# Window-attention tail: a new buffer for the last value block, the mLSTM-half gain/split work moved earlier, and the residual reload reordered

A Trainium2 kernel in raw Bass, reviewed for correctness before it was run.

## The reference

~~~python
import jax, jax.numpy as jnp
from jax import lax
import numpy as np
D_MODEL = 1024
BATCH = 1
SEQ = 1024
DEPTH = 1
DEC_BATCH = 8
DEC_SEQ = 8
PAST_LEN = 1024
PAGE_SIZE = 128
HEAD_DIM = 64
N_ATT_HEADS = 8
ATT_WIDTH = N_ATT_HEADS * HEAD_DIM
N_ML_HEADS = 8
ML_WIDTH = N_ML_HEADS * HEAD_DIM
DIL_GROUPS = ((128, 1), (512, 4), (2048, 16))
W_MAX = max(w for w, _ in DIL_GROUPS)
ML_CHUNK = 64
CONV_W = 4
N_MEM = 256
N_X_HEADS = 4
X_HEAD_DIM = D_MODEL // N_X_HEADS
D_FF = -(-8 * D_MODEL // (3 * 256)) * 256
RMS_EPS = 1e-6
NEG_INIT = -1e30
PROJ_SPLITS = (ATT_WIDTH, ATT_WIDTH, ATT_WIDTH, 2 * ML_WIDTH, ML_WIDTH, ML_WIDTH, N_ML_HEADS, N_ML_HEADS)
N_IN = sum(PROJ_SPLITS)
kernel_name = 'hybrid_dilated_attn_mlstm_decoder_step'
def rmsnorm(x, g):
    xf = x.astype(jnp.float32)
    y = xf * lax.rsqrt(jnp.mean(xf * xf, axis=-1, keepdims=True) + RMS_EPS)
    return (y * g.astype(jnp.float32)).astype(x.dtype)
def heads(t, n):
    return t.reshape(t.shape[:-1] + (n, t.shape[-1] // n))
def split_proj(z):
    parts, o = [], 0
    for w in PROJ_SPLITS:
        parts.append(z[..., o:o + w])
        o += w
    return parts
def alibi_slopes(n):
    return jnp.exp2(-8.0 * (jnp.arange(n, dtype=jnp.float32) + 1.0) / n)
def dilated_prompt(q, k, v, window, dil, slopes):
    B, S, H, Dh = q.shape
    band = window // dil
    L = S // dil
    nb = -(-L // band)
    Lp = nb * band
    def to_res(t):
        t = t.reshape(B, L, dil, H, Dh).transpose(0, 2, 1, 3, 4).reshape(B * dil, L, H, Dh)
        t = jnp.pad(t, ((0, 0), (0, Lp - L), (0, 0), (0, 0)))
        return t.reshape(B * dil, nb, band, H, Dh)
    def with_prev(t):
        prev = jnp.pad(t, ((0, 0), (1, 0), (0, 0), (0, 0), (0, 0)))[:, :-1]
        return jnp.concatenate([prev, t], axis=2)
    qb = to_res(q)
    ke, ve = with_prev(to_res(k)), with_prev(to_res(v))
    s = jnp.einsum('bnqhd,bnkhd->bnhqk', qb, ke).astype(jnp.float32) * (Dh ** -0.5)
    qi = jnp.arange(band)[:, None]
    kj = jnp.arange(2 * band)[None, :]
    delta = band + qi - kj
    key_m = (jnp.arange(nb)[:, None, None] - 1) * band + kj[None]
    valid = ((delta >= 0) & (delta <= band))[None] & (key_m >= 0)
    bias = -slopes[:, None, None] * (delta * dil).astype(jnp.float32)[None]
    s = jnp.where(valid[None, :, None], s + bias[None, None], -jnp.inf)
    lse = jax.nn.logsumexp(s, axis=-1)
    p = jnp.exp(s - lse[..., None])
    o = jnp.einsum('bnhqk,bnkhd->bnqhd', p.astype(v.dtype), ve).astype(jnp.float32)
    def from_res(t):
        t = t.reshape((B, dil, Lp) + t.shape[3:])[:, :, :L]
        t = jnp.moveaxis(t, 1, 2)
        return t.reshape((B, S) + t.shape[3:])
    return from_res(o), from_res(lse.transpose(0, 1, 3, 2))
def dilated_sample(q, kk, vv, wb, window, dil, slopes):
    T, Dh = q.shape[1], q.shape[3]
    n_keys = window // dil + 1
    kidx = jnp.arange(n_keys)
    idx = wb + jnp.arange(T)[:, None] - kidx[None, :] * dil
    valid = idx >= 0
    idx_c = jnp.clip(idx, 0)
    kg = jnp.take(kk, idx_c, axis=1)
    vg = jnp.take(vv, idx_c, axis=1)
    s = jnp.einsum('bthd,btkhd->bthk', q, kg).astype(jnp.float32) * (Dh ** -0.5)
    bias = -slopes[:, None] * (kidx * dil).astype(jnp.float32)[None]
    s = jnp.where(valid[None, :, None, :], s + bias[None, None], -jnp.inf)
    lse = jax.nn.logsumexp(s, axis=-1)
    p = jnp.exp(s - lse[..., None])
    o = jnp.einsum('bthk,btkhd->bthd', p.astype(vv.dtype), vg).astype(jnp.float32)
    return o, lse
def combine_groups(outs, lses):
    w = jax.nn.softmax(jnp.stack(lses), axis=0)
    return jnp.einsum('gbth,gbthd->bthd', w, jnp.stack(outs))
def causal_conv(xp, w, b):
    T = xp.shape[1] - CONV_W + 1
    out = b.astype(xp.dtype)
    for j in range(CONV_W):
        out = out + xp[:, j:j + T] * w[j].astype(xp.dtype)
    return out
def mlstm_inputs(qk_conv, mv, mi, mf, b_ig, b_fg):
    qk = jax.nn.silu(qk_conv.astype(jnp.float32))
    q = heads(qk[..., :ML_WIDTH], N_ML_HEADS)
    k = heads(qk[..., ML_WIDTH:], N_ML_HEADS) * (HEAD_DIM ** -0.5)
    v = heads(mv.astype(jnp.float32), N_ML_HEADS)
    ig = mi.astype(jnp.float32) + b_ig.astype(jnp.float32)
    lf = jax.nn.log_sigmoid(mf.astype(jnp.float32) + b_fg.astype(jnp.float32))
    return q, k, v, ig, lf
def mlstm_chunk(carry, xs):
    C, n, m = carry
    q, k, v, ig, lf = xs
    L = q.shape[1]
    b = jnp.cumsum(lf, axis=1)
    causal = jnp.tril(jnp.ones((L, L), dtype=bool))
    log_d = b[:, :, None, :] - b[:, None, :, :] + ig[:, None, :, :]
    log_d = jnp.where(causal[None, :, :, None], log_d, -jnp.inf)
    log_inter = b + m[:, None, :]
    m_t = jnp.maximum(log_inter, jnp.max(log_d, axis=2))
    d_w = jnp.exp(log_d - m_t[:, :, None, :])
    inter_w = jnp.exp(log_inter - m_t)
    a = jnp.einsum('bthd,bshd->btsh', q, k) * d_w
    num = jnp.einsum('btsh,bshd->bthd', a, v) + inter_w[..., None] * jnp.einsum('bthk,bhkv->bthv', q, C)
    den = jnp.sum(a, axis=2) + inter_w * jnp.einsum('bthk,bhk->bth', q, n)
    h = num / jnp.maximum(jnp.abs(den), jnp.exp(-m_t))[..., None]
    m_new = m_t[:, -1]
    w_s = jnp.exp(b[:, -1:, :] - b + ig - m_new[:, None, :])
    decay = jnp.exp(b[:, -1] + m - m_new)
    C_new = decay[..., None, None] * C + jnp.einsum('bsh,bshk,bshv->bhkv', w_s, k, v)
    n_new = decay[..., None] * n + jnp.einsum('bsh,bshk->bhk', w_s, k)
    return (C_new, n_new, m_new), h
def merge_mixers(att, ml_h, mo, p, dtype):
    B, T = att.shape[:2]
    att = att.reshape(B, T, ATT_WIDTH).astype(dtype)
    ml = (jax.nn.sigmoid(mo.astype(jnp.float32) + p['b_og'].astype(jnp.float32)) * ml_h).astype(dtype)
    cat = jnp.concatenate([rmsnorm(att, p['g_attn_out']), rmsnorm(ml, p['g_mlstm_out'])], axis=-1)
    return cat @ p['w_out']
def cross_attn(hn, mem_k, mem_v, w_cq, w_co):
    B, T, _ = hn.shape
    q = heads(hn @ w_cq, N_X_HEADS)
    s = jnp.einsum('bthd,bmhd->bhtm', q, mem_k.astype(q.dtype)).astype(jnp.float32) * (X_HEAD_DIM ** -0.5)
    pr = jax.nn.softmax(s, axis=-1).astype(hn.dtype)
    o = jnp.einsum('bhtm,bmhd->bthd', pr, mem_v.astype(hn.dtype)).reshape(B, T, N_X_HEADS * X_HEAD_DIM)
    return o @ w_co
def tail(h1, mem_k, mem_v, p):
    h2 = h1 + cross_attn(rmsnorm(h1, p['g_cross']), mem_k, mem_v, p['w_cq'], p['w_co'])
    hn = rmsnorm(h2, p['g_ffn'])
    return h2 + (jax.nn.silu(hn @ p['w_gate']) * (hn @ p['w_up'])) @ p['w_down']
def prompt_layer(x, mem, p):
    B, S, _ = x.shape
    z = rmsnorm(x, p['g_mix']) @ p['w_in']
    aq, ak, av, qk_pre, mv, mo, mi, mf = split_proj(z)
    aq, ak, av = heads(aq, N_ATT_HEADS), heads(ak, N_ATT_HEADS), heads(av, N_ATT_HEADS)
    slopes = alibi_slopes(N_ATT_HEADS)
    outs, lses = [], []
    for window, dil in DIL_GROUPS:
        o, l = dilated_prompt(aq, ak, av, window, dil, slopes)
        outs.append(o)
        lses.append(l)
    att = combine_groups(outs, lses)
    xp = jnp.pad(qk_pre, ((0, 0), (CONV_W - 1, 0), (0, 0)))
    q, k, v, ig, lf = mlstm_inputs(causal_conv(xp, p['conv_w'], p['conv_b']), mv, mi, mf, p['b_ig'], p['b_fg'])
    nc = S // ML_CHUNK
    def to_chunks(t):
        return jnp.moveaxis(t.reshape((B, nc, ML_CHUNK) + t.shape[2:]), 1, 0)
    init = (jnp.zeros((B, N_ML_HEADS, HEAD_DIM, HEAD_DIM), jnp.float32),
            jnp.zeros((B, N_ML_HEADS, HEAD_DIM), jnp.float32),
            jnp.full((B, N_ML_HEADS), NEG_INIT, jnp.float32))
    (C, n, m), hs = lax.scan(mlstm_chunk, init, (to_chunks(q), to_chunks(k), to_chunks(v), to_chunks(ig), to_chunks(lf)))
    ml_h = jnp.moveaxis(hs, 0, 1).reshape(B, S, ML_WIDTH)
    h1 = x + merge_mixers(att, ml_h, mo, p, x.dtype)
    mem_n = rmsnorm(mem, p['g_mem'])
    mem_k = heads(mem_n @ p['w_ck'], N_X_HEADS)
    mem_v = heads(mem_n @ p['w_cv'], N_X_HEADS)
    h = tail(h1, mem_k, mem_v, p)
    keep = min(W_MAX, S)
    return h, (ak[:, S - keep:], av[:, S - keep:], xp[:, -(CONV_W - 1):], C, n, m, mem_k, mem_v)
def sample_layer(x, win_k, win_v, mem_k, mem_v, conv_buf, C0, n0, m0, p):
    B, T, _ = x.shape
    z = rmsnorm(x, p['g_mix']) @ p['w_in']
    aq, ak, av, qk_pre, mv, mo, mi, mf = split_proj(z)
    aq, ak, av = heads(aq, N_ATT_HEADS), heads(ak, N_ATT_HEADS), heads(av, N_ATT_HEADS)
    wb = win_k.shape[1]
    kk = jnp.concatenate([win_k.astype(ak.dtype), ak], axis=1)
    vv = jnp.concatenate([win_v.astype(av.dtype), av], axis=1)
    slopes = alibi_slopes(N_ATT_HEADS)
    outs, lses = [], []
    for window, dil in DIL_GROUPS:
        o, l = dilated_sample(aq, kk, vv, wb, window, dil, slopes)
        outs.append(o)
        lses.append(l)
    att = combine_groups(outs, lses)
    xp = jnp.concatenate([conv_buf.astype(qk_pre.dtype), qk_pre], axis=1)
    q, k, v, ig, lf = mlstm_inputs(causal_conv(xp, p['conv_w'], p['conv_b']), mv, mi, mf, p['b_ig'], p['b_fg'])
    carry = (C0.astype(jnp.float32), n0.astype(jnp.float32), m0.astype(jnp.float32))
    (C, n, m), hch = mlstm_chunk(carry, (q, k, v, ig, lf))
    ml_h = hch.reshape(B, T, ML_WIDTH)
    h1 = x + merge_mixers(att, ml_h, mo, p, x.dtype)
    h = tail(h1, mem_k, mem_v, p)
    keep = min(W_MAX, kk.shape[1])
    return h, (kk[:, kk.shape[1] - keep:], vv[:, vv.shape[1] - keep:], xp[:, -(CONV_W - 1):], C, n, m)
def setup_inputs(seed: int = 0) -> dict:
    key = jax.random.key(seed)
    ks = jax.random.split(key, 40)
    f = jnp.float32
    def nrm(k, shape, scale):
        return jax.random.normal(k, shape, f) * scale
    def gain(k, n):
        return 1.0 + 0.02 * jax.random.normal(k, (n,), f)
    win_len = min(W_MAX, PAST_LEN)
    return {
        'x_prompt': nrm(ks[0], (BATCH, SEQ, D_MODEL), 1.0),
        'x_sample': nrm(ks[1], (DEC_BATCH, DEC_SEQ, D_MODEL), 1.0),
        'mem_prompt': nrm(ks[2], (BATCH, N_MEM, D_MODEL), 1.0),
        'cache_win_k': nrm(ks[3], (DEC_BATCH, win_len, N_ATT_HEADS, HEAD_DIM), 1.0),
        'cache_win_v': nrm(ks[4], (DEC_BATCH, win_len, N_ATT_HEADS, HEAD_DIM), 1.0),
        'cache_mem_k': nrm(ks[5], (DEC_BATCH, N_MEM, N_X_HEADS, X_HEAD_DIM), 1.0),
        'cache_mem_v': nrm(ks[6], (DEC_BATCH, N_MEM, N_X_HEADS, X_HEAD_DIM), 1.0),
        'state_conv': nrm(ks[7], (DEC_BATCH, CONV_W - 1, 2 * ML_WIDTH), 1.0),
        'state_mlstm_C': nrm(ks[8], (DEC_BATCH, N_ML_HEADS, HEAD_DIM, HEAD_DIM), 0.1),
        'state_mlstm_n': nrm(ks[9], (DEC_BATCH, N_ML_HEADS, HEAD_DIM), 0.1),
        'state_mlstm_m': nrm(ks[10], (DEC_BATCH, N_ML_HEADS), 1.0),
        'g_mix': gain(ks[11], D_MODEL),
        'w_in': nrm(ks[12], (D_MODEL, N_IN), D_MODEL ** -0.5),
        'conv_w': nrm(ks[13], (CONV_W, 2 * ML_WIDTH), CONV_W ** -0.5),
        'conv_b': nrm(ks[14], (2 * ML_WIDTH,), 0.02),
        'b_ig': nrm(ks[15], (N_ML_HEADS,), 0.1),
        'b_fg': jnp.linspace(3.0, 6.0, N_ML_HEADS, dtype=f) + nrm(ks[16], (N_ML_HEADS,), 0.01),
        'b_og': nrm(ks[17], (ML_WIDTH,), 0.02),
        'g_attn_out': gain(ks[18], ATT_WIDTH),
        'g_mlstm_out': gain(ks[19], ML_WIDTH),
        'w_out': nrm(ks[20], (ATT_WIDTH + ML_WIDTH, D_MODEL), (ATT_WIDTH + ML_WIDTH) ** -0.5),
        'g_cross': gain(ks[21], D_MODEL),
        'g_mem': gain(ks[22], D_MODEL),
        'w_cq': nrm(ks[23], (D_MODEL, N_X_HEADS * X_HEAD_DIM), D_MODEL ** -0.5),
        'w_ck': nrm(ks[24], (D_MODEL, N_X_HEADS * X_HEAD_DIM), D_MODEL ** -0.5),
        'w_cv': nrm(ks[25], (D_MODEL, N_X_HEADS * X_HEAD_DIM), D_MODEL ** -0.5),
        'w_co': nrm(ks[26], (N_X_HEADS * X_HEAD_DIM, D_MODEL), (N_X_HEADS * X_HEAD_DIM) ** -0.5),
        'g_ffn': gain(ks[27], D_MODEL),
        'w_gate': nrm(ks[28], (D_MODEL, D_FF), D_MODEL ** -0.5),
        'w_up': nrm(ks[29], (D_MODEL, D_FF), D_MODEL ** -0.5),
        'w_down': nrm(ks[30], (D_FF, D_MODEL), D_FF ** -0.5),
        'g_final': gain(ks[31], D_MODEL),
    }
def reference(x_prompt, x_sample, mem_prompt, cache_win_k, cache_win_v, cache_mem_k, cache_mem_v,
              state_conv, state_mlstm_C, state_mlstm_n, state_mlstm_m,
              g_mix, w_in, conv_w, conv_b, b_ig, b_fg, b_og, g_attn_out, g_mlstm_out, w_out,
              g_cross, g_mem, w_cq, w_ck, w_cv, w_co, g_ffn, w_gate, w_up, w_down, g_final):
    p = dict(g_mix=g_mix, w_in=w_in, conv_w=conv_w, conv_b=conv_b, b_ig=b_ig, b_fg=b_fg, b_og=b_og,
             g_attn_out=g_attn_out, g_mlstm_out=g_mlstm_out, w_out=w_out, g_cross=g_cross, g_mem=g_mem,
             w_cq=w_cq, w_ck=w_ck, w_cv=w_cv, w_co=w_co, g_ffn=g_ffn, w_gate=w_gate, w_up=w_up, w_down=w_down)
    h_p, h_s = x_prompt, x_sample
    for _ in range(DEPTH):
        h_p, st_p = prompt_layer(h_p, mem_prompt, p)
        h_s, st_s = sample_layer(h_s, cache_win_k, cache_win_v, cache_mem_k, cache_mem_v,
                                 state_conv, state_mlstm_C, state_mlstm_n, state_mlstm_m, p)
    y_prompt = rmsnorm(h_p, g_final)
    y_sample = rmsnorm(h_s, g_final)
    win_k_p, win_v_p, conv_p, C_p, n_p, m_p, mem_k_p, mem_v_p = st_p
    win_k_s, win_v_s, conv_s, C_s, n_s, m_s = st_s
    return (y_prompt, y_sample, win_k_p, win_v_p, conv_p, C_p, n_p, m_p, mem_k_p, mem_v_p,
            win_k_s, win_v_s, conv_s, C_s, n_s, m_s)
_drawn_inputs = setup_inputs
def setup_inputs(seed=0):
    import zlib
    import numpy as np
    out = dict(_drawn_inputs(seed))
    spreads = {}
    factors = {'b_og': 8.0,
     'g_attn_out': 5.672,
     'g_mlstm_out': 5.506,
     'g_cross': 8.0,
     'g_mem': 2.829,
     'g_ffn': 5.596,
     'g_final': 2.899}
    for name, (base, spread) in spreads.items():
        noise = np.random.default_rng([zlib.crc32(name.encode()), seed]).standard_normal(out[name].shape)
        drawn = base * np.exp(spread * noise) if base else spread * noise
        out[name] = __import__('jax').numpy.asarray(drawn.astype(out[name].dtype))
    for name, factor in factors.items():
        out[name] = (out[name] * factor).astype(out[name].dtype)
    return out
~~~

## The kernel before

This version passed the check below.

Parts that the change does not touch are left out, as marked.

~~~python
from contextlib import ExitStack
import numpy as np
import concourse.bass as bass
from concourse import mybir
F32 = mybir.dt.float32
F32R = mybir.dt.float32r
ALU = mybir.AluOpType
ACT = mybir.ActivationFunctionType
AX_X = mybir.AxisListType.X
P = 128
D = 1024
KB = D // P
SEQ = 1024
DB, DT = 8, 8
NS = DB * DT
N = SEQ + NS
TT = 9
PAST = 1024
H, HD = 8, 64
NP = H // 2
AW = H * HD
NMEM, XH, XD = 256, 4, 256
FB = 22
FGROUPS = (6, 6, 6, 4)
D_FF = FB * P
EPS = 1e-6
NEG = -1e30
CHUNKS = ((0, 384), (384, 384), (768, 320))
NC = SEQ // P
G_MIX, G_CROSS, G_MEM, G_FFN, G_FINAL = 0, 8, 16, 24, 32
G_ATT, G_ML, CONV_W, CONV_B, B_OG, N_PAR = 40, 44, 48, 80, 88, 92
# ... lines 32 to 70 left out
def build(nc, A, O):
    with ExitStack() as ctx:
        def sem(name):
            return ctx.enter_context(nc.semaphore(name))
        PS = ctx.enter_context(nc.psum_tensor("psum", [P, 8, 512], F32))
        BASE = 16512
        AT = {"ident": 0, "ones": 128, "params_T": 256, "eps": 352, "small": 360, "sample_q_wide": 512,
# ... lines 78 to 82 left out
        HB = sb("wide", P, AT["end"] - AT["wide"])
        XT0 = sb("residual_T_first", P, KB * N, at=AT["wide"])
        BIG = KB * N
        XTF = sb("residual_T", P, KB * N, at=AT["wide"] + BIG + 4352)
        XHI, XLO = (sb(n, P, KB * N, dt=F32R) for n in ("x_hi", "x_lo"))
        XN = sb("work_1", P, KB * N, at=AT["x_hi"])
        XW = sb("work_2", P, KB * N, at=AT["x_lo"])
        WRT = sb("weights_work", P, 6144, at=AT["weights"])
        RAW = sb("weights_raw", P, 2 * KB * P, at=AT["weights"])
        WHI = sb("weights_hi", P, 2 * KB * P, at=AT["weights"] + 2 * KB * P, dt=F32R)
        WLO = sb("weights_lo", P, 2 * KB * P, at=AT["weights"] + 4 * KB * P, dt=F32R)
        GHI = sb("hidden_hi", P, 6 * N, at=AT["wide"], dt=F32R)
        GLO = sb("hidden_lo", P, 6 * N, at=AT["wide"] + 6 * N, dt=F32R)
        SC = sb("scratch", P, 4352)
        IDENT = sb("ident", P, P)
        ONES = sb("ones", P, P)
        PAR = sb("params_T", P, N_PAR)
        EPSC = sb("eps", P, 1)
        QX = sb("sample_q_wide", P, NP, DB, 32)
        KNEW = sb("sample_k_new", P, NP, NS)
        VNEW = sb("sample_v_new", NS, AW)
        SMALL = sb("small", P, 96)
        XT_DRAM = nc.dram_tensor("residual_T_dram", [P, KB * N], F32, kind="Internal").ap()
# ... lines 106 to 113 left out
        XT = cut(XTF, 0, KB, N)
# ... lines 115 to 140 left out
        class Chain:
            def __init__(self, eng, s):
                self.eng, self.sem, self.n, self.phase = eng, s, 0, 0
            def __call__(self, ins):
                self.n += 1
                ins.then_inc(self.sem, 1)
                self.eng.wait_ge(self.sem, self.n)
            def meet(self):
                self.phase += 1
                self.eng.drain().then_inc(phase_done, 1)
                self.eng.wait_ge(phase_done, 4 * self.phase)
        def w_view(w, c0=0, r0=0, nk=KB):
            return w[r0:r0 + nk * P, :].rearrange("(k p) n -> p k n", p=P)[:, :, c0:]
        def proj_load(sp, views, blocks, n0, nk=KB, start=0):
            m = len(views)
            for j in range(start, blocks):
# ... lines 157 to 159 left out
                sp.dma_start(raw[:, b % 2, 0:nk], views[j % m][:, :, (j // m) * P:(j // m + 1) * P]).then_inc(w_landed[b % 2], 16)
        def split_at(dve, b, nk=KB):
            w = b % 2
            dve.wait_ge(w_landed[w], 16 * (b // 2 + 1))
# ... lines 164 to 221 left out
        def add_square(dve, acc, k, cols, j0):
# ... lines 223 to 226 left out
            else:
                nc.vector.tensor_copy(acc[:, 0:cols], nsq[:, (j0 + k) % 2, 0:cols]).then_inc(sq_summed, 1)
        def high(src, hi, k, cols, gain):
            nc.scalar.activation(hi[:, k, 0:cols], src[:, k, 0:cols], ACT.Copy, scale=PAR[:, gain + k:gain + k + 1]).then_inc(n_high, 1)
        def low(dve, src, hi, lo, k, cols, gain, s0):
            dve.wait_ge(n_high, s0 + k + 1)
            nc.vector.scalar_tensor_tensor(out=lo[:, k, 0:cols], in0=src[:, k, 0:cols], scalar=PAR[:, gain + k:gain + k + 1],
                                           in1=hi[:, k, 0:cols].bitcast(F32), op0=ALU.mult, op1=ALU.subtract).then_inc(n_low, 1)
        HALF = SEQ // 2
        sums_taken, tail_ready = sem("sums_taken"), sem("sums_tail_ready")
        def sums_tensor(pe, acc, summed, sums):
            pe.wait_ge(summed, sums)
            for h in range(2):
                mm = nc.tensor.matmul(PS[:, 6 + h, :], ONES[:, :], acc[:, h * HALF:(h + 1) * HALF], start=True, stop=True)
            mm.then_inc(bcast_ready, 1)
        def sums_tail_tensor(pe, acc, n):
            pe.wait_ge(sums_taken, n + 1)
            nc.tensor.matmul(PS[:, 6, 0:NS], ONES[:, :], acc[:, SEQ:N], start=True, stop=True).then_inc(tail_ready, 1)
        def rnorm_scalar(act, r0, n, width=D):
            act.wait_ge(bcast_ready, r0 + 1)
            for h in range(2):
                last = nc.scalar.activation(nr[:, h * HALF:(h + 1) * HALF], PS[:, 6 + h, :], ACT.Ln, bias=EPSC[:, 0:1], scale=1.0 / width)
# ... lines 249 to 261 left out
        def lows(pe, s0):
            return lambda k: pe.wait_ge(n_low, s0 + k + 1)
        xs = cut(HB, BIG, TT, D)
        par_rows = cut(SC, 0, P)
# ... lines 266 to 301 left out
        cache_stored = sem("cache_stored")
        def cache_copy(eng, b, which):
            o, a = (("win_k_s", "cache_win_k"), ("win_v_s", "cache_win_v"))[which]
            eng.dma_start(O[o][b, 0:PAST].rearrange("(p r) h d -> p (r h d)", p=P),
# ... lines 306 to 311 left out
        SPARE = sb("spare", P, SEQ, at=AT["sample_q_wide"] + NP * DB * 32)
# ... lines 313 to 372 left out
        UNITS = [(p, qb) for p in range(NP) for qb in range(NC)]
        GROUPS = [(u, e, g) for u, (p, qb) in enumerate(UNITS) for e in range(2) for g in range((qb + 4) // 4)]
# ... lines 375 to 491 left out
        ATT_SUMS, CONV_X, ML_SUMS, MEM_SUMS = 1, 2, 3, 4
# ... lines 493 to 504 left out
        mv = cut(HB, BIG + 2 * NP * N, NP, N)
        sig_o = cat[:, NP:2 * NP, :]
        V1W = HD + 1
        WIDE = 96
        VPAD = 32
# ... lines 510 to 522 left out
        m_out, bgate = cut(gate_small, 32, DB + 1), cut(gate_small, 41, 2)
        ktok = cut(XW, 0, TT, AW)
        gate_w = cut(WRT, 5120, KB, P)
        g_raw = cut(SC, N, N)
        gb, rows4, gw = (cut(SC, j * N, N) for j in range(3))
        gf, gi, gm = (cut(HB, AW0 + j * N, N) for j in range(1, 4))
        gu = cut(XW, TT * AW, N)
        conv_acc = cut(SC, 0, N), cut(SC, 2 * N, N)
        conv_tail = SMALL[:, 72:96].rearrange("p (k j) -> p k j", k=KB)
# ... lines 532 to 566 left out
        def gates_tensor(pe):
            pe.wait_ge(gw_split, 1)
            products(0, (xhi, xlo), KB, CHUNKS).then_inc(gate_ready, 1)
        def gates_vector(dve):
            dve.wait_ge(gate_ready, 1)
# ... lines 572 to 615 left out
        def conv_weight(j, k):
            return PAR[:, CONV_W + 8 * j + k:CONV_W + 8 * j + k + 1]
        def conv_bias(k):
            return PAR[:, CONV_B + k:CONV_B + k + 1]
        def conv_block(dve, k):
            chain = chains["dve"]
# ... lines 622 to 658 left out
        BIASED, ROWS_MADE, ROWS_READY = 1, 2, 3
# ... lines 660 to 794 left out
        hout = cut(SC, 3592, H, HD)
        kw = cut(XW, TT * AW + N, AW)
        cst = cut(XN, ML0 + 3448, NP, 2 * V1W)
        den = SMALL[:, 16:24]
        rden = SMALL[:, 24:32]
        sample_c = cut(WRT, 0, DB, NP * 2 * V1W)
        q_mask = cut(HB, BIG + 2 * NP * N, DB, NP * NS)
        kwm = cut(SC, 2048, 2, AW)
        n_rows = cut(HB, BIG + 2 * NP * N + DB * NP * NS, P)
        n_stage = cut(HB, BIG + 2 * NP * N + 4096, 40)
# ... lines 805 to 809 left out
        def place(h):
            return 4 * (h % 2) + h // 2
        def scores_tensor(pe, c, n):
            t0 = c * P
# ... lines 814 to 881 left out
        def bank2(n, b, banks=2):
            return PS[0:n, b:b + banks, :].rearrange("p a (h t) -> p (a h) t", h=4)[:, :, 0:n]
        def chunk_weights(dve, c, n):
            dve.wait_ge(c_e, c + 1)
# ... lines 886 to 908 left out
        def chunk_place(dve, c, n, t0):
            dve.wait_ge(c_ht, c + 1)
            nc.vector.tensor_tensor(sig_o[:, :, t0:t0 + n], PS[:, 4, :].rearrange("p (j t) -> p j t", j=NP)[:, :, 0:n],
                                    sig_o[:, :, t0:t0 + n], ALU.mult).then_inc(c_cat, 1)
        def state_decay(state, c):
            for e in range(2):
# ... lines 915 to 1039 left out
        KT = PAST // P
        kc = cut(XW, 0, KT * AW), cut(XW, KT * AW, KT * AW), cut(HB, BIG + 2 * NP * N, KT * AW)
        kT = cut(HB, BIG, NP, PAST), cut(HB, BIG + 4096, NP, PAST)
        wo = cut(HB, BIG + 8192, 2, 2 * P)
        vc = cut(XN, 0, KT * AW), cut(XN, KT * AW, KT * AW), cut(WRT, 0, KT * AW)
        wl = cut(SC, 0, PAST + NS)
        wbias = cut(SC, PAST + NS, PAST)
# ... lines 1047 to 1051 left out
        wk_taken = [sem(f"wk_taken{i}") for i in range(2)]
        wk_turned, ws_ready, wl_ready, wp_ready, wp_turned, wp_taken, wo_ready, wo_taken, wl_free = (
            sem(n) for n in ("wk_turned", "ws_ready", "wl_ready", "wp_ready", "wp_turned", "wp_taken",
                             "wo_ready", "wo_taken", "wl_free"))
        def load_k(sp, b):
            if b >= 3:
                sp.wait_ge(wk_turned, NP * 2 * (b - 2))
            sp.dma_start(kc[b % 3].rearrange("p (t n) -> p t n", n=AW),
                         A["cache_win_k"][b].rearrange("(p t) h d -> p t (h d)", p=P)).then_inc(kc_landed[b % 3], 16)
        def win_load_first(sp):
            sp.wait_ge(phase_done, 4 * PH["sample"])
            load_k(sp, 1)
            load_k(sp, 2)
            sp.dma_start(wbias, A["sample_bias"]).then_inc(wb_landed, 16)
            sp.dma_start(wnew, A["sample_new_bias"]).then_inc(wb_landed, 16)
        def win_load(sp):
            load_k(sp, 3)
            sp.wait_ge(out_stored, 16 * mark["state"])
            load_v(sp, 1)
            load_v(sp, 2)
            for b in range(4, DB):
                load_k(sp, b)
        def load_v(eng, b):
            eng.dma_start(vc[b % 3].rearrange("p (t n) -> p t n", n=AW),
                          A["cache_win_v"][b].rearrange("(p t) h d -> p t (h d)", p=P)).then_inc(vc_landed[b % 3], 16)
        def win_tensor(pe):
            def turn_k(b, p):
                if p == 0:
                    pe.wait_ge(kc_landed[b % 3], 16 * (b // 3 + 1))
                kb = kc[b % 3].rearrange("p (t n) -> p t n", n=AW)
                for half in range(2):
                    if b or p:
                        pe.wait_ge(wk_taken[half], NP * b + p)
                    for j in range(4):
                        mm = nc.tensor.transpose(PS[:, half, j * P:(j + 1) * P], kb[:, 4 * half + j, p * P:(p + 1) * P],
                                                 IDENT[:, :])
                    mm.then_inc(wk_turned, 1)
            def scores(b):
                e, pair = b % 2, b // 2
                for half in range(2):
                    pe.wait_ge(wk_taken[half], NP * (b + 1))
                if e == 0 and pair:
                    pe.wait_ge(wl_ready, pair)
                k = kT[b % 2]
                for c, w in enumerate((512, 512, NS)):
# ... lines 1097 to 1105 left out
                    turn_k(b + 1, 3)
            def turn_p(pair):
                pe.wait_ge(wp_ready, pair + 1)
                for q in range(3):
                    n = 3 * pair + q
                    if n >= 2:
                        pe.wait_ge(wp_taken, n - 1)
                    if q < 2:
                        for j in range(4):
                            mm = nc.tensor.transpose(PS[:, 5 + n % 2, j * P:(j + 1) * P], wl[:, (4 * q + j) * P:(4 * q + j + 1) * P],
                                                     IDENT[:, :])
                    else:
                        mm = nc.tensor.transpose(PS[0:NS, 5 + n % 2, 0:P], wl[:, PAST:PAST + NS], IDENT[:, :])
                    mm.then_inc(wp_turned, 1)
            def values(pair):
                pe.wait_ge(wp_taken, 3 * pair + 3)
                if pair:
                    pe.wait_ge(wo_taken, pair)
                for e in range(2):
                    b = 2 * pair + e
                    pe.wait_ge(vc_landed[b % 3], 16 * (b // 3 + 1))
                    vb = vc[b % 3].rearrange("p (t n) -> p t n", n=AW)
                    for t in range(KT + 1):
                        for p in range(NP):
                            rows = slice(32 * p, 32 * p + 32)
                            w, v = (wpt[:, t, rows], vb[:, t, p * P:(p + 1) * P]) if t < KT else \
                                (wpt[0:NS, t, rows], VNEW[:, p * P:(p + 1) * P])
                            mm = nc.tensor.matmul(PS[rows, 7, e * P:(e + 1) * P], w, v, start=(t == 0), stop=(t == KT),
                                                  tile_position=(0, 32 * p))
                    mm.then_inc(wo_ready, 1)
            def turn_o(pair):
                pe.wait_ge(wv_taken, pair + 1)
                for e in range(2):
                    mm = nc.tensor.transpose(PS[:, 7, e * P:(e + 1) * P], wo[:, pair % 2, e * P:(e + 1) * P], IDENT[:, :])
                mm.then_inc(wo_turned, 1)
            for p in range(NP):
                turn_k(0, p)
            for b in range(DB):
                scores(b)
                if b >= 2:
                    (turn_p if b % 2 == 0 else values)(b // 2 - 1)
                if b >= 4 and b % 2 == 0:
                    turn_o(b // 2 - 2)
# ... lines 1149 to 1153 left out
        wv_taken, wo_turned = sem("wv_taken"), sem("wo_turned")
        def take_k(eng, half, b):
            for p in range(NP):
                eng.wait_ge(wk_turned, 2 * (NP * b + p) + half + 1)
                if p == 0 and b >= 2:
                    eng.wait_ge(ws_ready, b - 1)
                out, src = kT[b % 2][:, p, 512 * half:512 * half + 512], PS[:, half, :]
                ins = nc.vector.tensor_copy(out, src) if half else nc.scalar.activation(out, src, ACT.Copy)
                ins.then_inc(wk_taken[half], 1)
        def win_scalar(act):
            def take_p(pair):
                for q in range(3):
                    n = 3 * pair + q
                    act.wait_ge(wp_turned, n + 1)
                    if q == 0 and pair:
                        act.wait_ge(wo_ready, 2 * pair)
                    if q < 2:
                        last = nc.scalar.activation(wpt[:, 4 * q:4 * q + 4, :], PS[:, 5 + n % 2, :].rearrange("p (a b) -> p a b", a=4), ACT.Copy)
                    else:
                        last = nc.scalar.activation(wpt[0:NS, KT, :], PS[0:NS, 5 + n % 2, 0:P], ACT.Copy)
                    last.then_inc(wp_taken, 1)
            def take_values(pair):
                act.wait_ge(wo_ready, 2 * pair + 2)
                nc.scalar.activation(wo[:, pair % 2, :], PS[:, 7, 0:2 * P], ACT.Copy).then_inc(wv_taken, 1)
            take_k(act, 0, 0)
            for b in range(DB):
                if b + 1 < DB:
                    take_k(act, 0, b + 1)
                if b >= 4 and b % 2 == 0:
                    take_values(b // 2 - 2)
                if b % 2:
                    act.wait_ge(wl_ready, b // 2 + 1)
                    nc.scalar.activation(wl[:, :], wl[:, :], ACT.Exp, bias=negm[:, 0:1], scale=-1.0, accum_out=asum[:, 0:1]).then_inc(wl_free, 1)
                    if b >= 3:
                        act.wait_ge(wo_ready, b - 2)
                        load_v(act, b)
                        if b + 1 < DB:
                            act.wait_ge(wo_ready, b - 1)
                            load_v(act, b + 1)
                elif b:
                    take_p(b // 2 - 1)
            take_values(DB // 2 - 2)
            take_p(DB // 2 - 1)
            ml_rnorm_scalar(act)
            take_values(DB // 2 - 1)
        def win_vector(dve):
            chain = chains["dve"]
            def softmax(pair):
                dve.wait_ge(ws_ready, 2 * pair + 2)
                if pair:
                    dve.wait_ge(wp_turned, 3 * pair)
                else:
                    dve.wait_ge(wb_landed, 32)
                nc.vector.tensor_tensor_reduce(wl[:, 0:PAST], PS[:, 2:4, :].rearrange("p a b -> p (a b)"), wbias, -1.0, -3 * NEG,
                                               ALU.add, ALU.min, amax[:, 0:1])
                chain(nc.vector.tensor_tensor_reduce(wl[:, PAST:PAST + NS], PS[:, 4, 0:NS], wnew[:, pair * NS:(pair + 1) * NS],
                                                     -1.0, -3 * NEG, ALU.add, ALU.min, amax[:, 1:2]))
                nc.vector.tensor_tensor(negm[:, 0:1], amax[:, 0:1], amax[:, 1:2], ALU.min).then_inc(wl_ready, 1)
                dve.wait_ge(wl_free, pair + 1)
                chain(nc.vector.reciprocal(arec[:, 0:1], asum[:, 0:1]))
                nc.vector.tensor_scalar(wl[:, :], wl[:, :], arec[:, 0:1], None, ALU.mult).then_inc(wp_ready, 1)
            def output(pair):
                dve.wait_ge(wo_turned, pair + 1)
                for e in range(2):
                    b = 2 * pair + e
                    for r in range(2):
                        rows = slice(HD * r, HD * r + HD)
                        c0 = 16 * e + DT * r
                        src = PS[rows, 7, e * P:(e + 1) * P].rearrange("p (j c) -> p j c", j=NP)[:, :, c0:c0 + DT]
                        last = nc.vector.tensor_copy(cat[rows, 0:NP, SEQ + b * DT:SEQ + (b + 1) * DT], src)
                last.then_inc(wo_taken, 1)
            take_k(dve, 1, 0)
            for b in range(DB):
                if b + 1 < DB:
                    take_k(dve, 1, b + 1)
                if b % 2:
                    softmax(b // 2)
                elif b >= 4:
                    output(b // 2 - 2)
            output(DB // 2 - 2)
            output(DB // 2 - 1)
        ml_sums, ml_square = cut(WRT, 4160, N), cut(WRT, 4160 + N, N // 2)
        nr_ml, out_part = cut(HB, BIG, N), cut(HB, BIG + N, 2, N)
        att_tail_square = cut(SC, 0, NP, NS)
        att_tail_ready, ml_half_ready, ml_half_taken = (
            sem("att_tail_ready"), sem("ml_half_ready"), sem("ml_half_taken"))
        xt_back = [sem(f"xt_back{i}") for i in range(2)]
        def ml_squares_pool(pool):
            chain = chains["pool"]
            pool.wait_ge(out_stored, 16 * mark["state"])
            for t0 in (0, N // 2):
                acc = ml_sums[:, t0:t0 + N // 2]
                for k in range(NP):
                    x = sig_o[:, k, t0:t0 + N // 2]
                    if k == 0:
                        last = nc.gpsimd.tensor_tensor(acc, x, x, ALU.mult)
                    else:
                        chain(nc.gpsimd.tensor_tensor(ml_square, x, x, ALU.mult))
                        last = nc.gpsimd.tensor_tensor(acc, acc, ml_square, ALU.add)
                    if k + 1 < NP or t0 == 0:
                        chain(last)
            last.then_inc(pool_made, 1)
        def ml_sums_tensor(pe):
            pe.wait_ge(pool_made, ML_SUMS)
            for i, t0 in enumerate((0, HALF, SEQ)):
                w = min(HALF, N - t0)
                mm = nc.tensor.matmul(PS[:, 2 + i, 0:w], ONES[:, :], ml_sums[:, t0:t0 + w], start=True, stop=True)
            mm.then_inc(bcast_ready, 1)
        def ml_rnorm_scalar(act):
            act.wait_ge(bcast_ready, J["ml"][1] + 1)
            for i, t0 in enumerate((0, HALF, SEQ)):
                w = min(HALF, N - t0)
                last = nc.scalar.activation(nr_ml[:, t0:t0 + w], PS[:, 2 + i, 0:w], ACT.Ln, bias=EPSC[:, 0:1], scale=1.0 / AW)
            chains["act"](last)
            nc.scalar.activation(nr_ml, nr_ml, ACT.Exp, scale=-0.5).then_inc(rnorm_ready, 1)
        def att_tail_vector(dve):
            dve.wait_ge(wo_taken, DB // 2)
            x = cat[:, 0:NP, SEQ:N]
            chains["dve"](nc.vector.tensor_tensor(att_tail_square, x, x, ALU.mult))
            nc.vector.tensor_reduce(att_sums[:, SEQ:N], att_tail_square.rearrange("p k t -> p t k"), AX_X, ALU.add)\
                .then_inc(att_tail_ready, 1)
        def out_loads(sp):
            w = [w_view(A["w_out"])]
            sp.wait_ge(wo_ready, 6)
            proj_load(sp, w, 2, NB["out"])
            sp.wait_ge(xt_stored, 16)
            sp.wait_ge(out_stored, 16 * mark["state"])
            sp.wait_ge(ws_ready, DB)
            for j in (0, 1, 2, 4, 5, 6, 7, 3):
                if j == 3:
                    sp.wait_ge(wo_turned, DB // 2)
                sp.dma_start(XT[:, j, :], XT_DRAM[:, j * N:(j + 1) * N]).then_inc(xt_back[j // 4], 16)
            proj_load(sp, w, 3, NB["out"], start=2)
            mem_load(sp)
            proj_load(sp, w, 8, NB["out"], start=3)
        def out_tensor_halves(pe):
            n0 = NB["out"]
            pe.wait_ge(rnorm_ready, J["ml"][1] + 1)
            def ml_first(k):
                pe.wait_ge(n_low, J["ml"][2] + k + 1)
            def att_first(k):
                pe.wait_ge(n_low, J["att"][2] + k + 1)
                if k == 1:
                    sums_tensor(pe, att_sums, att_tail_ready, 1)
                if k == 3:
                    sums_tail_tensor(pe, att_sums, 1)
            for j in range(KB):
                pe.wait_ge(w_split, n0 + j + 1)
                if j:
                    pe.wait_ge(ml_half_taken, j)
                products(0, (xhi, xlo), NP, CHUNKS, (lambda k: None) if j else ml_first, (n0 + j) % 2, NP).then_inc(ml_half_ready, 1)
                if j:
                    pe.wait_ge(z_taken, n0 + j)
                products(1, (xhi, xlo), NP, CHUNKS, (lambda k: None) if j else att_first, (n0 + j) % 2, 0).then_inc(z_ready, 1)
                if j in (2, 3):
                    mem_turn_tensor(pe, (2 * j - 4, 2 * j - 3))
                if j == 5:
                    mem_sums_tensor(pe)
        def out_scalar_halves(act):
            for k in range(NP):
                high(sig_o, xhi[:, NP:], k, N, G_ML)
            act.wait_ge(wo_taken, DB // 2)
            for k in range(NP):
                high(cat, xhi, k, N, G_ATT)
            rnorm_scalar(act, J["att"][1], 1, AW)
        def out_vector_halves(dve):
            chain, n0 = chains["dve"], NB["out"]
            split_at(dve, n0)
            for k in range(NP):
                low(dve, sig_o, xhi[:, NP:], xlo[:, NP:], k, N, G_ML, J["ml"][2])
            split_at(dve, n0 + 1)
            for k in range(NP):
                low(dve, cat, xhi, xlo, k, N, G_ATT, J["att"][2])
            dve.wait_ge(rnorm_ready, J["ml"][1] + 1)
            for j in range(KB):
                dve.wait_ge(ml_half_ready, j + 1)
                for c, (t0, w) in enumerate(CHUNKS):
                    last = nc.vector.tensor_tensor(out_part[:, 0, t0:t0 + w], PS[:, c, 0:w], nr_ml[:, t0:t0 + w], ALU.mult)
                last.then_inc(ml_half_taken, 1)
                if j % 4 == 0:
                    dve.wait_ge(xt_back[j // 4], 64)
                dve.wait_ge(ml_half_taken, j + 1)
                chain(nc.vector.tensor_tensor(XT[:, j], XT[:, j], out_part[:, 0], ALU.add))
                if j == 0:
                    dve.wait_ge(rnorm_ready, J["att"][1] + 1)
                dve.wait_ge(z_ready, n0 + j + 1)
                for c, (t0, w) in enumerate(CHUNKS):
                    last = nc.vector.tensor_tensor(out_part[:, 1, t0:t0 + w], PS[:, 3 + c, 0:w], nr[:, t0:t0 + w], ALU.mult)
                chain(last)
                nc.vector.tensor_tensor(XT[:, j], XT[:, j], out_part[:, 1], ALU.add).then_inc(z_taken, 1)
                split_at(dve, n0 + j + 2 if j + 2 < KB else NB["mk"] + j + 2 - KB)
                if j in (2, 3):
                    mem_turn_vector(dve, (2 * j - 4, 2 * j - 3))
                if j in (5, 6):
                    for k in range(4 * j - 20, 4 * j - 16):
                        low(dve, mem_T, mhi, mlo, k, NMEM, G_MEM, J["mem"][2])
                if j:
                    add_square(dve, nacc, j - 1, N, J["cross"][0])
# ... lines 1352 to 1391 left out
        def mem_sums_tensor(pe):
            pe.wait_ge(pool_made, MEM_SUMS)
            nc.tensor.matmul(PS[:, 6, 0:NMEM], ONES[:, :], macc, start=True, stop=True).then_inc(bcast_ready, 1)
        def mem_rnorm_scalar(act):
            act.wait_ge(bcast_ready, J["mem"][1] + 1)
            chains["act"](nc.scalar.activation(mnr, PS[:, 6, 0:NMEM], ACT.Ln, bias=EPSC[:, 0:1], scale=1.0 / D))
            nc.scalar.activation(mnr, mnr, ACT.Exp, scale=-0.5).then_inc(rnorm_ready, 1)
# ... lines 1399 to 1457 left out
        def cross_scalar(act):
            def high(t):
                act.wait_ge(xo_ready, t + 1)
                nc.scalar.activation(yhi[:, :, t * P:(t + 1) * P], PS[:, 6:8, :].rearrange("p a (j n) -> p (a j) n", j=4), ACT.Copy)\
                    .then_inc(xo_high, 1)
            for t in range(NC):
# ... lines 1464 to 1474 left out
                if t:
                    high(t - 1)
            high(NC - 1)
        out8 = PS[:, 6:8, :].rearrange("p a (j n) -> p (a j) n", j=4)
        xo_high = sem("xo_high")
        def cross_vector(dve):
            chain = chains["dve"]
            def maxima(t):
# ... lines 1483 to 1487 left out
                nc.vector.tensor_reduce(xmax[:, s4:s4 + 4], PS[:, b0:b0 + 2, :].rearrange("p a (h m) -> p (a h) m", h=2), AX_X, ALU.max,
                                        negate=True).then_inc(xm_ready, 1)
            def low(t):
                dve.wait_ge(xo_high, t + 1)
                nc.vector.tensor_tensor(xlo[:, :, t * P:(t + 1) * P], out8, yhi[:, :, t * P:(t + 1) * P].bitcast(F32), ALU.subtract)\
                    .then_inc(xo_taken, 1)
            maxima(0)
            for t in range(NC):
# ... lines 1496 to 1502 left out
                if t:
                    low(t - 1)
            low(NC - 1)
        ck = cut(WRT, 0, 3, 2 * D)
        cv = cut(XN, 0, 4, 2 * D)
# ... lines 1508 to 1517 left out
        def k_slot(b):
            return (b + 1) % 3
        def xsample_load(sp):
            sp.wait_ge(phase_done, 4 * PH["cq"])
# ... lines 1522 to 1541 left out
        def xsample_tensor(pe):
# ... lines 1543 to 1557 left out
            for quad in range(2):
# ... lines 1559 to 1584 left out
                for i in range(4):
                    vb = cv[:, i, :].rearrange("p (t n) -> p t n", n=D)
                    c0 = (i % 2) * XD
                    for m in range(2):
                        for h in range(XH):
                            rows = slice(32 * h, 32 * h + 32)
                            mm = nc.tensor.matmul(PS[rows, 4 + i // 2, c0:c0 + XD], ypt[:, m, rows], vb[:, m, h * XD:(h + 1) * XD],
                                                  start=(m == 0), stop=(m == 1), tile_position=(0, 32 * h))
                    mm.then_inc(yo_ready, 1)
# ... lines 1594 to 1598 left out
        def sample_out(quad, k, x):
            i, half, t0 = k // 2, k % 2, SEQ + (4 * quad + k // 2) * DT
            src = PS[:, 6 + k // 4, (k % 4) * P:(k % 4 + 1) * P].rearrange("p (h c) -> p h c", h=XH)
            return x[:, half::2, t0:t0 + DT], src[:, :, DT * i:DT * i + DT]
        def xsample_scalar(act):
            act.wait_ge(out_stored, 16 * mark["mkv"])
# ... lines 1605 to 1630 left out
        def xsample_vector(dve):
            for quad in range(2):
# ... lines 1633 to 1640 left out
                for k in range(KB):
                    (hi, src), (lo, _) = sample_out(quad, k, yhi), sample_out(quad, k, xlo)
                    last = nc.vector.tensor_tensor(lo, src, hi.bitcast(F32), ALU.subtract)
                last.then_inc(yo_taken, 1)
# ... lines 1645 to 1647 left out
        def ffn_tensor(pe, nb, n0, q0, others, before_first=lambda k: None):
            def pair(i, first, before=lambda k: None):
                for s in range(2):
# ... lines 1651 to 1653 left out
                    else:
                        pe.wait_ge((gate_taken, up_taken)[s], i + q0)
                    products(s, (xhi, xlo), KB, CHUNKS, (lambda k: None) if s else before).then_inc(z_ready, 1)
            pair(0, True, before_first)
            with pe.Fori(1, nb) as i:
# ... lines 1659 to 1669 left out
        def ffn_vector(dve, nb, n0, q0):
            for i in range(nb):
                q, gate, up = q0 + i, n0 + 2 * i, n0 + 2 * i + 1
                nk = KB if i + 1 < nb else nb
                split_at(dve, gate + 2, nk)
                dve.wait_ge(z_ready, gate + 1)
                if q >= 2:
# ... lines 1677 to 1679 left out
                last.then_inc(gate_taken, 1)
                split_at(dve, up + 2, nk)
                dve.wait_ge(z_ready, up + 1)
                if q >= 1:
# ... lines 1684 to 1692 left out
        LAST = len(FGROUPS) - 1
# ... lines 1694 to 1699 left out
        STEPS = [(c, j) for c in range(len(CHUNKS)) for j in range(KB)]
        TILES = [[(t, min(P, t0 + w - t * P)) for t in range(t0 // P, -(-(t0 + w) // P))] for t0, w in CHUNKS]
# ... lines 1702 to 1710 left out
        def last_tensor(pe):
# ... lines 1712 to 1720 left out
            def token_sums(c):
# ... lines 1722 to 1724 left out
                for a, (t, n) in enumerate(TILES[c]):
                    mm = nc.tensor.matmul(PS[0:n, 6 + c % 2, a:a + 1], f_sum[c % 2][:, a * P:a * P + n], ONES[:, 0:1], start=True, stop=True)
                mm.then_inc(bcast_ready, 1)
            pe.wait_ge(gate_taken, LQ0 + LK)
            pe.wait_ge(up_taken, LQ0 + LK)
# ... lines 1730 to 1750 left out
        def last_vector(dve):
            n0, s0 = NB[f"down{LAST}"], J["final"][0]
            def add_squares(i):
# ... lines 1754 to 1760 left out
                else:
                    if c == 2:
                        dve.wait_ge(bcast_ready, J["final"][1] + 1)
                    nc.vector.tensor_copy(acc, sq).then_inc(sq_summed, 1)
            def scale(c, tiles):
# ... lines 1766 to 1784 left out
        def last_scalar(act):
# ... lines 1786 to 1797 left out
            def token_norms(c):
                act.wait_ge(bcast_ready, J["final"][1] + c + 1)
                full = sum(1 for _, n in TILES[c] if n == P)
                parts = [(P, slice(0, full))] + ([(NS, slice(full, 3))] if full < 3 else [])
# ... lines 1802 to 1835 left out
        PH = {name: i + 1 for i, name in enumerate(order)}
        groups = [(n, sum(FGROUPS[:g])) for g, n in enumerate(FGROUPS)]
        NB = {}
# ... lines 1839 to 1843 left out
        MCH = ((0, NMEM),)
        J = {"x": (0, 0, 0), "ml": (0, 1, 8), "att": (0, 2, 12), "cross": (0, 4, 24), "mem": (0, 3, 16), "ffn": (8, 5, 32),
# ... lines 1846 to 1871 left out
        def _(sp):
# ... lines 1873 to 1876 left out
            sp.dma_start(XT_DRAM, XT0[:, :]).then_inc(xt_stored, 16)
            proj_load(sp, [w_view(win, AW)], 8, NB["akv"])
            sp.wait_ge(phase_done, 4 * PH["att_proj"])
            kv_store(sp)
# ... lines 1881 to 1883 left out
            sp.wait_ge(logit_ready, 2 * len(UNITS))
            proj_load(sp, [w_view(win, 3 * AW)], 2, NB["qk"])
            ml_early_loads(sp)
            proj_load(sp, [w_view(win, 3 * AW)], 8, NB["qk"], start=2)
            proj_load(sp, [w_view(win, 5 * AW)], 4, NB["mv"])
            proj_load(sp, [w_view(win, 6 * AW)], 4, NB["mo"])
            conv_store(sp)
            sp.wait_ge(out_stored, 16 * mark["conv_rows"])
# ... lines 1892 to 1915 left out
        def _(pe):
            c = chains["pe"] = Chain(pe, None)
            turn_tensor(pe)
            c.meet()
            proj_tensor(pe, (xhi, xlo), 4, NB["aq"], before_first=lows(pe, J["x"][2]), before_second=sums_hooks(pe, nacc, x_summed, 5, 0, 3, 5))
            proj_tensor(pe, (xhi, xlo), 8, NB["akv"])
            c.meet()
            kv_turn_tensor(pe)
# ... lines 1924 to 1927 left out
            pe.wait_ge(gates_read, 1)
            proj_tensor(pe, (xhi, xlo), 8, NB["qk"])
            proj_tensor(pe, (xhi, xlo), 4, NB["mv"])
            sample_rows_tensor(pe)
# ... lines 1932 to 2139 left out
_INS = ['x_prompt', 'x_sample', 'mem_prompt', 'cache_win_k', 'cache_win_v', 'cache_mem_k', 'cache_mem_v', 'state_conv',
# ... lines 2141 to 2143 left out
_OUTS = [('y_p', (1, SEQ, D)), ('y_s', (DB, DT, D)), ('win_k_p', (1, SEQ, H, HD)), ('win_v_p', (1, SEQ, H, HD)),
# ... lines 2145 to 2148 left out
def kernel(**inputs):
# ... lines 2150 to 2155 left out
    for name, a in given.items():
        arrays[f"in_{name}_dram"] = a
        ins[name] = nc.dram_tensor(f"in_{name}_dram", a.shape, F32, kind="ExternalInput").ap()
    for name, shape in _OUTS:
        outs[name] = nc.dram_tensor(f"out_{name}_dram", shape, F32, kind="ExternalOutput").ap()
# ... lines 2161 to 2164 left out
~~~

## The change

The last sample's cached values (batch 7) go into the third key buffer, which is free once batch 5's keys are turned. Their load can then start two steps earlier, and `vc[1]` is released once batch 4's values are consumed. The scalar and vector engines use that space, and otherwise idle time at the end of the window phase, to form the hi/lo parts of the mLSTM half and split the first `w_out` block. The residual reload returns to plain order because its upper half now shares memory with the last value block.

~~~diff
--- before.py
+++ after.py
@@ -1070,10 +1070,12 @@
             load_v(sp, 1)
             load_v(sp, 2)
             for b in range(4, DB):
                 load_k(sp, b)
+        def v_buffer(b):
+            return kc[2] if b == DB - 1 else vc[b % 3]
         def load_v(eng, b):
-            eng.dma_start(vc[b % 3].rearrange("p (t n) -> p t n", n=AW),
+            eng.dma_start(v_buffer(b).rearrange("p (t n) -> p t n", n=AW),
                           A["cache_win_v"][b].rearrange("(p t) h d -> p t (h d)", p=P)).then_inc(vc_landed[b % 3], 16)
         def win_tensor(pe):
             def turn_k(b, p):
                 if p == 0:
@@ -1123,9 +1125,9 @@
                     pe.wait_ge(wo_taken, pair)
                 for e in range(2):
                     b = 2 * pair + e
                     pe.wait_ge(vc_landed[b % 3], 16 * (b // 3 + 1))
-                    vb = vc[b % 3].rearrange("p (t n) -> p t n", n=AW)
+                    vb = v_buffer(b).rearrange("p (t n) -> p t n", n=AW)
                     for t in range(KT + 1):
                         for p in range(NP):
                             rows = slice(32 * p, 32 * p + 32)
                             w, v = (wpt[:, t, rows], vb[:, t, p * P:(p + 1) * P]) if t < KT else \
@@ -1183,18 +1185,25 @@
                     take_values(b // 2 - 2)
                 if b % 2:
                     act.wait_ge(wl_ready, b // 2 + 1)
                     nc.scalar.activation(wl[:, :], wl[:, :], ACT.Exp, bias=negm[:, 0:1], scale=-1.0, accum_out=asum[:, 0:1]).then_inc(wl_free, 1)
-                    if b >= 3:
+                    if b in (3, 5):
                         act.wait_ge(wo_ready, b - 2)
                         load_v(act, b)
-                        if b + 1 < DB:
-                            act.wait_ge(wo_ready, b - 1)
-                            load_v(act, b + 1)
+                        act.wait_ge(wo_ready, b - 1)
+                        load_v(act, b + 1)
+                    if b == 5:
+                        act.wait_ge(wk_turned, NP * 2 * 6)
+                        load_v(act, DB - 1)
                 elif b:
                     take_p(b // 2 - 1)
             take_values(DB // 2 - 2)
+            act.wait_ge(wo_ready, 5)
+            for k in range(2):
+                high(sig_o, xhi[:, NP:], k, N, G_ML)
             take_p(DB // 2 - 1)
+            for k in range(2, NP):
+                high(sig_o, xhi[:, NP:], k, N, G_ML)
             ml_rnorm_scalar(act)
             take_values(DB // 2 - 1)
         def win_vector(dve):
             chain = chains["dve"]
@@ -1230,8 +1239,13 @@
                     softmax(b // 2)
                 elif b >= 4:
                     output(b // 2 - 2)
             output(DB // 2 - 2)
+            dve.wait_ge(wk_turned, NP * 2 * DB)
+            for k in range(NP):
+                low(dve, sig_o, xhi[:, NP:], xlo[:, NP:], k, N, G_ML, J["ml"][2])
+            dve.wait_ge(bcast_ready, J["ml"][1] + 1)
+            split_at(dve, NB["out"])
             output(DB // 2 - 1)
         ml_sums, ml_square = cut(WRT, 4160, N), cut(WRT, 4160 + N, N // 2)
         nr_ml, out_part = cut(HB, BIG, N), cut(HB, BIG + N, 2, N)
         att_tail_square = cut(SC, 0, NP, NS)
@@ -1278,9 +1292,9 @@
             proj_load(sp, w, 2, NB["out"])
             sp.wait_ge(xt_stored, 16)
             sp.wait_ge(out_stored, 16 * mark["state"])
             sp.wait_ge(ws_ready, DB)
-            for j in (0, 1, 2, 4, 5, 6, 7, 3):
+            for j in range(KB):
                 if j == 3:
                     sp.wait_ge(wo_turned, DB // 2)
                 sp.dma_start(XT[:, j, :], XT_DRAM[:, j * N:(j + 1) * N]).then_inc(xt_back[j // 4], 16)
             proj_load(sp, w, 3, NB["out"], start=2)
@@ -1309,19 +1323,14 @@
                     mem_turn_tensor(pe, (2 * j - 4, 2 * j - 3))
                 if j == 5:
                     mem_sums_tensor(pe)
         def out_scalar_halves(act):
-            for k in range(NP):
-                high(sig_o, xhi[:, NP:], k, N, G_ML)
             act.wait_ge(wo_taken, DB // 2)
             for k in range(NP):
                 high(cat, xhi, k, N, G_ATT)
             rnorm_scalar(act, J["att"][1], 1, AW)
         def out_vector_halves(dve):
             chain, n0 = chains["dve"], NB["out"]
-            split_at(dve, n0)
-            for k in range(NP):
-                low(dve, sig_o, xhi[:, NP:], xlo[:, NP:], k, N, G_ML, J["ml"][2])
             split_at(dve, n0 + 1)
             for k in range(NP):
                 low(dve, cat, xhi, xlo, k, N, G_ATT, J["att"][2])
             dve.wait_ge(rnorm_ready, J["ml"][1] + 1)
~~~

## The check

The check is the build for the chip, then a run in the instruction-level simulator with its race detector on. The run must end, and the outputs must be finite and agree with the reference within bounds. The ways it can end:

A. it passes
B. a data race: two accesses to the same memory (SBUF, PSUM or DRAM) that nothing orders, a PSUM bank conflict among them
C. a semaphore race: a wait that different increments can meet, or an increment or clear that is not ordered with a wait and can change what the wait sees
D. deadlock or hang: instructions wait on each other for ever, whether the build finds the cycle, the simulator stops, or the run times out
E. NaN or inf turns up in an output or on the way
F. wrong values: finite, but they differ from the reference by more than the check allows
G. a read of memory that was never written or still holds another tile's data, or an access out of bounds
H. the build refuses the kernel: no space, an operand or instruction that the hardware rules do not allow, or a check of the builder such as low-precision accumulation
I. the chip stops the program with an error

## The review, before the run

**Address map.** N = 1088 and BIG = 8704.
- `kc[2]` is HB 17408–21504, which lies inside `XT[:, 4..7]`.
- `kT[1]` is HB 12800–16896 and `wo` is 16896–17408. Both overlap `XT[:, 0..3]`.
- `xhi[:, NP:]`, taking `xhi` to be the natural view of `XHI`, is XN 4352–8704. That overlaps `vc[1]` (4096–8192) and not `vc[0]`.
- `xlo[:, NP:]` is XW 4352–8704, which overlaps `kc[1]`.

**V7 into `kc[2]`.** K2 and K5 are the only keys held there. `wk_turned` rises by 8 per batch, so `act.wait_ge(wk_turned, NP * 2 * 6)` is 48, which means K5 has been read. No later key uses the slot. The memory reuse is safe.

**XT reload over V7.** The j = 3 wait `sp.wait_ge(wo_turned, DB // 2)` now precedes j = 4..7. `wo_turned` 4 follows `wv_taken` 4, which follows `wo_ready` 8, so V7 has been consumed. Each `xt_back` still receives 64. Safe.

**Early `high`.** V4 is the last tenant of `vc[1]`. `take_values(2)` already waits for `wo_ready` 6, so the new wait for 5 is covered. V6 sits in `vc[0]`, below 4352. Safe.

**Early `low`.** `dve.wait_ge(wk_turned, NP * 2 * DB)` is 64, so every key has been turned. The `n_high` and `n_low` bases stay at 8 and then 12, in the same order as before. Safe.

**Early `split_at`.** WLO overlaps `ml_sums` and `ml_square` (WRT 4160–5792). The wait for `bcast_ready` 2 follows the PE matmuls that read the sums. WHI overlaps V5, and the raw load follows `wo_ready` 6. Safe.

**Deadlock.** DVE runs `output(2)` before the new block, so `values(3)` gets `wo_taken` 3. `low` k = 2, 3 waits for ACT's `take_p(3)`, which needs softmax 3 and `values(2)`, both already done. ACT's existing `ml_rnorm_scalar` before `take_values(3)` forces `ml_sums_tensor` ahead of `turn_o(3)` on PE, so DVE's new wait adds no cycle.

**Landing semaphores: the least trusted place.** `load_v` changes the buffer through `v_buffer(b)` but still signals `vc_landed[b % 3]`. V1, V4 and V7 therefore share `vc_landed[1]`, with PE waits of 16, 32 and 48.

Previously V7 was issued after `wo_ready` 5. That follows `values(2)` consuming V4, so PE's wait for 32 had already passed.

Now V7 is issued at ACT's b = 5, after `wo_ready` 4 and `wk_turned` 48. In PE order, `values(1)` gives `wo_ready` 4 at b = 5, and K5 was turned during the scores of b = 4. PE waits for V4 with `pe.wait_ge(vc_landed[b % 3], 16 * (b // 3 + 1))` only in `values(2)`, at b = 7. Nothing between ACT's V4 issue at b = 3 and its V7 issue waits for V4 to land.

So V4 and V7 may be in flight together on one semaphore. The wait for 32 can be met by V1's 16 plus V7's 16, or by any mix of the two. The Trainium skill's "DMA: Bandwidth & Descriptors" page says completion is not FIFO per issuing engine and asks for one semaphore per in-flight slot. Both loads leaving from ACT's queue is therefore not an order. V7 has a fourth buffer but no fourth semaphore.

In simulated time V4 has probably landed long before, so the values would likely be right. A detector that asks which increments can meet a wait should still object. Every other shared landing counter in view either is reissued only after its earlier wait (`kc_landed`, the old `vc_landed`) or is waited for its full total (`xt_back`, `wb_landed`).

**Numerics and shapes.** The operations and operands are the same and V7's layout is unchanged. No new dtype or unwritten read appears.

A 24%, B 7%, C 61%, D 3%, E 1%, F 2%, G 1%, H 1%, I 0%.

Forecast: C

## The result

The version failed with a semaphore race.

~~~text
SemaphoreRace: PE (I-4030) waits for semaphore $191 vc_landed1 >= 32, which can be met by Activation (I-9306) (incremented it to 32) and also by Activation (I-9341) (incremented it to 48): on hardware the wait may pass after either.
~~~

## The repair

A later version passed the same check. Against the failing version:

~~~diff
--- before.py
+++ after.py
@@ -1180,26 +1180,24 @@
             take_k(act, 0, 0)
             for b in range(DB):
                 if b + 1 < DB:
                     take_k(act, 0, b + 1)
                 if b >= 4 and b % 2 == 0:
                     take_values(b // 2 - 2)
                 if b % 2:
                     act.wait_ge(wl_ready, b // 2 + 1)
                     nc.scalar.activation(wl[:, :], wl[:, :], ACT.Exp, bias=negm[:, 0:1], scale=-1.0, accum_out=asum[:, 0:1]).then_inc(wl_free, 1)
-                    if b in (3, 5):
+                    if b >= 3:
                         act.wait_ge(wo_ready, b - 2)
                         load_v(act, b)
-                        act.wait_ge(wo_ready, b - 1)
-                        load_v(act, b + 1)
-                    if b == 5:
-                        act.wait_ge(wk_turned, NP * 2 * 6)
-                        load_v(act, DB - 1)
+                        if b + 1 < DB:
+                            act.wait_ge(wo_ready, b - 1)
+                            load_v(act, b + 1)
                 elif b:
                     take_p(b // 2 - 1)
             take_values(DB // 2 - 2)
             act.wait_ge(wo_ready, 5)
             for k in range(2):
                 high(sig_o, xhi[:, NP:], k, N, G_ML)
             take_p(DB // 2 - 1)
             for k in range(2, NP):
                 high(sig_o, xhi[:, NP:], k, N, G_ML)
~~~

## Why

**The fault.** `v_buffer(b)` gives batch 7's values a buffer of their own, `kc[2]`. The signal stays as it was: `load_v` still ends in `.then_inc(vc_landed[b % 3], 16)`. Batches 1, 4 and 7 all have remainder 1, so V1, V4 and V7 raise the same semaphore, to 16, 32 and 48 in turn.

PE's waits on it are `pe.wait_ge(vc_landed[b % 3], 16 * (b // 3 + 1))`: 16 for batch 1, 32 for batch 4 and 48 for batch 7. SP issues V1. ACT issues V4 and V7. The two Activation increments in the message, to 32 and to 48, are therefore V4's and V7's loads, and the PE wait for 32 is batch 4's.

**Why nothing orders them.** Each batch raises `wo_ready` once, in batch order. `wo_ready` at b - 2 means that PE has finished the values of batch b - 3, which used the same landing semaphore, and so has passed its wait for it. Before the change every load issued in ACT's loop waited for `wo_ready` b - 2, and V7's was 5.

The change issues V7 in ACT's trip b = 5. The last `wo_ready` wait before it is `act.wait_ge(wo_ready, b - 1)`, which is 4. That shows batch 3 finished, one batch short.

The added `act.wait_ge(wk_turned, NP * 2 * 6)` is 48. It shows that the keys of batches 0 to 5 have been turned, so `kc[2]` may be overwritten. It says nothing about V4. In PE's order K5 is turned before `values(1)`, and batch 4's wait comes later, in `values(2)` at PE's b = 7.

V4 is issued in ACT's trip b = 3, after `wo_ready` 2. From there to V7's issue no wait depends on V4 having landed. Both loads can be in flight before PE has passed its wait for 32, so either increment can meet that wait, which is what the tool reports.

**The repair.** The condition is `if b >= 3:` again and the `if b == 5:` block is gone. V7 is issued in ACT's trip b = 7 after `act.wait_ge(wo_ready, b - 2)`, which is 5. The fifth increment is on the last matmul of batch 4's values, after PE's wait for 32 in the same stream. V7 can no longer raise the semaphore before that wait has passed.

This cures the fault: the issue is really ordered, and no wait is hidden from the checker. Dropping the `wk_turned` wait is safe, since PE turns K5 well before `values(2)`. It is not part of the cure.

**What has nothing to do with it.** The repair's diff leaves `v_buffer`, the early `high` and `low` calls, the early `split_at` and the reload order as they were, and that version passes. The new buffer itself was sound; the issue point was wrong for a shared counter. After the repair V7 still lies in `kc[2]`, so `vc[1]` is still free after batch 4, but V7's load no longer starts early.

A semaphore of V7's own, with PE waiting for 16 on it and the base that `mv_landed` takes for `vc_landed[1]` lowered from 48 to 32, should also remove the race and keep the early issue (not run).

**Not settled.** The message does not say at which value PE's wait passed in this run, or whether the outputs would have matched. In the run the load reported at 32 finished before the one at 48. The evidence does not show how close the two loads come in time on a chip.

## On a chip

It could do harm: if faster DMA engines post both V4's and V7's increments while a slower one still owes part of V4, the count can reach 32 and PE could read rows of `vc[1]` that still hold V1, giving wrong attention for batch 4 with no error. This rests on the Trainium skill's "DMA: Bandwidth & Descriptors" page, which reports stale reads on trn2 when two loads in flight shared a semaphore. V4 is issued about one pair of batches earlier, so the window may be rare; no chip run is shown.

## The review in hindsight

The review was right. The deciding step was to follow the signal apart from the buffer: "`load_v` changes the buffer through `v_buffer(b)` but still signals `vc_landed[b % 3]`". It then compared ACT's two issue points with PE's wait: "Nothing between ACT's V4 issue at b = 3 and its V7 issue waits for V4 to land." Checking that the old `wo_ready` 5 had supplied this order, and that the new 4 does not, turned a suspicion into a finding.

It also closed the memory question separately: V7's overwrite of `kc[2]` is safe, which left the landing counter as the doubtful part of V7's move.

One sentence is too broad: "The wait for 32 can be met by V1's 16 plus V7's 16, or by any mix of the two." V4 and V7 are both 128-partition loads from ACT's queue, and an engine's increment lands only after that engine's earlier writes. The mix across engines is the case that the skill page supports; V7's full 16 ahead of V4's is not. The conclusion does not depend on it.

## What to carry to other kernels

When a load gets a new buffer so that it can start earlier, check its completion semaphore as a separate resource. A wait that guarded reuse of the old buffer may also have kept two increments of one counter apart. For each load on a shared landing counter whose consumer waits for less than the full total, find the wait that proves that the previous one has landed, such as one that shows that the consumer has passed its wait for it. If none does, delay the issue until after such a wait, or give each in-flight slot its own semaphore, as the DMA skill page advises.
